# A change to a kernel

A Trainium2 kernel in raw Bass. Each change is traced through the code before it is run; then its result is given, and at the end why.

## The inputs

From the reference program:

~~~python
D_MODEL = 1024
BATCH = 1
SEQ = 512
DEPTH = 1
D_MIX = 2 * D_MODEL
D_ATT = D_MIX // 2
ATT_HEAD_DIM = 64
ATT_HEADS = D_ATT // ATT_HEAD_DIM
ATT_STEPS = 128
DILATIONS = (1, 4, 16)
D_SSM = D_MIX - D_ATT
SSM_HEAD_DIM = 64
SSM_HEADS = D_SSM // SSM_HEAD_DIM
SSM_GROUPS = 2
SSM_STATE = 128
CONV_WIDTH = 4
CHUNK = 128
D_CONV = D_SSM + 2 * SSM_GROUPS * SSM_STATE
D_IN_PROJ = 4 * D_ATT + D_SSM + D_CONV + SSM_HEADS
SPLITS = (D_ATT, 2 * D_ATT, 3 * D_ATT, 4 * D_ATT, 4 * D_ATT + D_SSM, 4 * D_ATT + D_SSM + D_CONV)
NORM_EPS = 1e-5
N_MIXERS = 2
EPS = 1e-6
GDN_QK_HEADS = 8
GDN_V_HEADS = 16
GDN_HEAD_DIM = 128
GDN_CONV = 4
GDN_CHUNK = 64
GDN_QK_W = GDN_QK_HEADS * GDN_HEAD_DIM
GDN_V_W = GDN_V_HEADS * GDN_HEAD_DIM
GDN_CONV_W = 2 * GDN_QK_W + GDN_V_W
GDN_IN = GDN_CONV_W + GDN_V_W + 2 * GDN_V_HEADS
NSA_HEADS = 16
NSA_GROUPS = 4
NSA_HPG = NSA_HEADS // NSA_GROUPS
NSA_HEAD_DIM = 64
NSA_CMP_LEN = 32
NSA_CMP_STRIDE = 16
NSA_SLC_LEN = 64
NSA_TOP_K = 8
def setup_inputs(seed=0):
    out = dict(first_inputs(seed))
    for name, value in second_inputs(seed + 1).items():
        if name != "x":
            out[name + "_2"] = value
    return out
def setup_inputs(seed=0):
    import zlib
    import numpy as np
    out = dict(_drawn_inputs(seed))
    spreads = {}
    factors = {'conv_b': 3.586, 'ada_b_2': 5.19, 'gdn_norm_w_2': 3.151}
    for name, (base, spread) in spreads.items():
        noise = np.random.default_rng([zlib.crc32(name.encode()), seed]).standard_normal(out[name].shape)
        drawn = base * np.exp(spread * noise) if base else spread * noise
        out[name] = jnp.asarray(drawn.astype(out[name].dtype))
    for name, factor in factors.items():
        out[name] = (out[name] * factor).astype(out[name].dtype)
    return out
~~~

## The kernel

This version passes the check below. Parts that the changes do not touch are left out, as marked.

~~~python
from contextlib import ExitStack
import numpy as np
import concourse.bass as bass
from concourse import mybir
F32 = mybir.dt.float32
F32R = mybir.dt.float32r
ALU = mybir.AluOpType
ACT = mybir.ActivationFunctionType
P = 128
SEQ, D_MODEL = 512, 1024
TT = SEQ // P
KT = D_MODEL // P
HALF = KT // 2
COLS = 512
# ... lines 15 to 26 left out
QK_HEADS, V_HEADS = 8, 16
# ... lines 28 to 80 left out
    def wait(self, n=None):
# ... lines 82 to 182 left out
class WeightStream:
# ... lines 184 to 210 left out
    def channels(self, pe, n, par, banks, x_hi, x_lo, banks_free):
        pe.wait_ge(banks_free, n + 1)
        for s in range(2):
            self.wait_unit(pe, s, n)
            for e in range(4):
                for kk in range(HALF):
                    k = HALF * s + kk
                    cols = slice(e * P, (e + 1) * P)
                    mm = three_products(self.nc, banks[:, 4 * par + e, :], self.hi[s][:, kk, cols],
                                        self.lo[s][:, kk, cols], x_hi[:, k, :], x_lo[:, k, :], k == 0, k == KT - 1)
            mm.then_inc(self.units_used, 1)
    def tokens(self, pe, n, par, banks, x_hi, x_lo, banks_free):
        pe.wait_ge(banks_free, n + 1)
        for s in range(2):
            self.wait_unit(pe, s, n)
            for t in range(TT):
                for kk in range(HALF):
                    k = HALF * s + kk
                    rows = slice(t * P, (t + 1) * P)
                    mm = three_products(self.nc, banks[:, 4 * par + t, :], x_hi[:, k, rows], x_lo[:, k, rows],
                                        self.hi[s][:, kk, :], self.lo[s][:, kk, :], k == 0, k == KT - 1)
# ... lines 232 to 285 left out
def projections1(nc, a, ahead, split, raw, masks, small, cond, resid, qk, vals, tok, xbc, dt, adt, bias_in, pool_dmas):
    w_in = a["w_in"][0].rearrange("(k p) c -> p k c", p=P)
    xT = a["xT"].rearrange("(k p) t -> p k t", p=P)
    B_QK, B_V, B_X, B_Z = 4, 2, D_CONV1 // COLS, 4
# ... lines 290 to 292 left out
    with ctx:
# ... lines 294 to 330 left out
        def _(sp):
# ... lines 332 to 355 left out
            with nc.sync.Fori(0, B_Z) as j:
# ... lines 357 to 361 left out
        def _(act):
# ... lines 363 to 412 left out
            for j in range(B_Z):
                if j + 1 < B_Z:
# ... lines 415 to 429 left out
        def _(dve):
# ... lines 431 to 477 left out
            with nc.vector.Fori(N_Z + 1, N_Z + B_Z) as n:
# ... lines 479 to 481 left out
        def _(pe):
# ... lines 483 to 498 left out
            for part in (x_hi, x_lo):
                for e in range(4):
                    for kk in range(HALF):
                        nc.tensor.matmul(ps[:, e, :], w.hi[0][:, kk, e * P:(e + 1) * P], part[:, kk, :],
                                         start=part is x_hi and kk == 0, stop=False, skip_group_check=True)
            w.wait_unit(pe, 0, 0)
            for e in range(4):
                for kk in range(HALF):
                    mm = nc.tensor.matmul(ps[:, e, :], w.lo[0][:, kk, e * P:(e + 1) * P], x_hi[:, kk, :],
# ... lines 508 to 511 left out
            for e in range(4):
                for kk in range(HALF):
                    k = HALF + kk
                    cols = slice(e * P, (e + 1) * P)
                    mm = three_products(nc, ps[:, e, :], w.hi[1][:, kk, cols], w.lo[1][:, kk, cols],
# ... lines 517 to 530 left out
            with nc.tensor.Fori(0, B_Z // 2) as i:
# ... lines 532 to 705 left out
def scan_and_output(nc, a, ahead, wba, wba_in, mix_in, split, raw, att_f, m_g, masks, small, resid, row_f, tok, xbc, dt, adt, modc,
# ... lines 707 to 717 left out
    with ctx:
# ... lines 719 to 797 left out
        def _(pe):
# ... lines 799 to 847 left out
            def unit_tile(u, t, bank, first, last, lows=False):
                s, k0 = u % 2, OUT_UNITS[u][1]
                rows = slice(t * P, (t + 1) * P)
                for kk in range(HALF):
                    if lows:
                        pe.wait_ge(m_lo_ok, k0 + kk + 1)
                    k = slot_of(k0 + kk)
                    mm = three_products(nc, ps[:, bank, :], m_hi[:, k, rows], m_lo[:, k, rows],
                                        w.hi[s][:, kk, :], w.lo[s][:, kk, :], first and kk == 0, last and kk == HALF - 1)
# ... lines 857 to 1193 left out
def second_mixer(nc, a, ahead, wba, wba_in, split, raw, masks, resid, row_f, modc, gain, small, z):
# ... lines 1195 to 1197 left out
    B_CONV, B_Z, N_BA = D_CONV2 // COLS, D_Z2 // COLS, 2 * V_HEADS
    NB, HB = 2, 4
    ctx = Phase(nc, "mixer2")
    with ctx:
# ... lines 1202 to 1249 left out
            h_hi.parts.append(early.enter_context(nc.sbuf_tensor("mixer2_hb_hi", [P, HALF, SEQ], F32R)))
            h_lo.parts.append(early.enter_context(nc.sbuf_tensor("mixer2_hb_lo", [P, HALF, SEQ], F32R)))
        vr_all = sb("vr", [P, 2, 2, TT, P])
        R = sb("R", [P, 2, P])
        w_sb = sb("w_sb", [P, 2, P])
        we = sb("we", [P, 2, P])
        qt = sb("qt", [P, 2, P])
        S = sb("S", [P, 2, P])
        junk = sb("junk", [P, 2, P])
        xn = z[:, :, 0:D_MODEL]
        h = space[:, 0:KT * SEQ].rearrange("p (k t) -> p k t", t=SEQ)
        tiles_out = flat(ring[:]).rearrange("p (e t) -> p e t", t=SEQ)
        PT = ring
        C = resid[:].rearrange("p t (m c) -> p (t m) c", c=P)
        strict, block32 = masks2[:, 0, :], masks2[:, 1, :]
        space_u = space[:, 0:2048].rearrange("p (s m c) -> p s m c", s=2, c=P)
        space_t = space[:, 2048:2048 + 2 * 1056].rearrange("p (s x) -> p s x", s=2)
        U = [space_u[:, s] for s in range(2)]
        KQm = space_u[:, 0, 4:8]
        Cc = flat(space_u[:, 1]).rearrange("p (m c) -> p m c", c=32)
        T, V = (space_t[:, s, 0:1024].rearrange("p (m c) -> p m c", c=P) for s in range(2))
        Cf, Uf = space_t[:, 0], space_t[:, 1]
        steps, E = es[:, 0], es[:, 1]
        O = [flat(es[:, s]).rearrange("p (h c e) -> p h c e", h=2, c=TT) for s in range(2)]
        vr = [vr_all[:, s] for s in range(2)]
        vst = flat(raw[1][:])[:, 0:2 * SEQ].rearrange("p (h t) -> p h t", h=2)
        vr_first = flat(raw[1][:])[:, 2 * SEQ:].rearrange("p (h c e) -> p h c e", h=2, c=TT)
        m_hi, m_lo = h_hi, h_lo
        partial = z[:, :, 0:D_MODEL]
        gated = flat(es[:, 0])
        halves = sums[:, :, 0, :]
        row_g, row_b = flat(Uc[:]), flat(Tc[:])
        diag = space_t[:, 0, 0:D_MODEL]
# ... lines 1283 to 1289 stand in the diff
        xn_ok = sem("xn_ok")
        h_turned = sem("h_turned")
        high_ok = sem("high_ok")
        h_ok = sem("h_ok")
        low_ok = sem("low_ok")
        banks_free = sem("banks_free")
        cw_in = sem("cw_in")
        ba_split = sem("ba_split")
        ba_made = sem("ba_made")
        ba_out = sem("ba_out")
        zeroed = sem("zeroed")
        spilled = [sem(f"spilled{i}") for i in range(2)]
        conv = ConvStream(nc, sem, pre, acc, cw, ps, False)
        beta_step = sem("beta_step")
        g_ok = sem("g_ok")
        zp_made, zp_half, zp_out = sem("zp_made"), sem("zp_half"), sem("zp_out")
        consts_in = sem("consts_in")
        sums_ok, decays_ok = sem("sums_ok"), sem("decays_ok")
        own_s = sem("own_s")
        pool_s = sem("pool_s")
        sel_ok = sem("sel_ok")
        st_in = [sem(f"st_in{i}") for i in range(2)]
        turned = sem("turned")
        sq_ok = sem("sq_ok")
        tok_out = sem("tok_out")
        kk_made = sem("kk_made")
        kk_out = sem("kk_out")
        steps_ok = sem("steps_ok")
        seg_made = sem("seg_made")
        e_ok = sem("e_ok")
        c_ok = sem("c_ok")
        pt_ok = sem("pt_ok")
# ... lines 1322 to 1335 left out
        r_ok, qt_ok = sem("r_ok"), sem("qt_ok")
        w_made, w_ok, o_made, o_ok = (sem(n) for n in ("w_made", "w_ok", "o_made", "o_ok"))
        s_ok = sem("s_ok")
        osq_ok = sem("osq_ok")
        rs_ok = sem("rs_ok")
        heads_out = sem("heads_out")
        z_gated, z_ok = sem("z_gated"), sem("z_ok")
        m_g_in, row_g_in, x_in = sem("m_g_in"), sem("row_g_in"), sem("x_in")
        m_turned, m_hi_ok, m_lo_ok = sem("m_turned"), sem("m_hi_ok"), sem("m_lo_ok")
        wo_in = [sem(f"wo_in{r}") for r in range(2)]
        wo_hi = sem("wo_hi")
        wo_lo = [sem(f"wo_lo{s}") for s in range(3)]
        yp_half, yp_made, yp_out = sem("yp_half"), sem("yp_made"), sem("yp_out")
        b_used = sem("b_used")
        acc_made = sem("acc_made")
        gate_in, gate_made, gate_out = sem("gate_in"), sem("gate_made"), sem("gate_out")
        part_ok = sem("part_ok")
        added, sum_ok, factor_ok, last_ok = sem("added"), sem("sum_ok"), sem("factor_ok"), sem("last_ok")
        out_s = sem("out_s")
        S_COUNT = (0, 1, 3, 5)
        OUT_UNITS = ((0, 0, 0, 0), (1, 0, 4, 0), (0, 0, 0, 1), (1, 1, 4, 1),
                     (0, 0, 8, 0), (1, 0, 12, 0), (0, 0, 8, 1), (2, 1, 12, 1))
        OUT_HI = [w.hi[0], w.hi[1], w3[0]]
        OUT_LO = [w.lo[0], w.lo[1], w3[1]]
        block = ctx.enter_context(nc.Block())
        def out_count(v, place):
            return sum(OUT_UNITS[n][place] == OUT_UNITS[v][place] for n in range(v + 1))
        def out_rest(engine, queue, v):
            slot, r = OUT_UNITS[v][:2]
            queue.wait_ge(wo_hi, v + 1)
            engine.tensor_tensor(OUT_LO[slot][:], raw[r][:], OUT_HI[slot][:], ALU.subtract).then_inc(wo_lo[slot], 1)
        def at(i, per_head, j, k):
            return i * (HB * per_head) + (per_head * j + k)
        def values_of(i, j):
            return vr[j % 2] if i or j else vr_first
        def doubling_parts(j):
            parts = []
            for lv in range(2):
                for kind in ("V", "Z", "T"):
                    if kind == "T" and lv == 1:
                        continue
                    parts += [(kind, lv, grp) for grp in range(2)]
            return parts
        UP, LOW = slice(0, 64), slice(64, P)
        SLOTS = (1, 3, 4, 5, 7, 8, 9, 11, 12, 13)
        def part_at(j, n):
            return doubling_parts(j)[SLOTS.index(n)] if n in SLOTS else None
        def expand_group(engine, j, grp, compact, full, done):
            src = compact[:, 8 * j + 4 * grp:8 * j + 4 * grp + 4, :]
            engine.tensor_tensor(full[:, 4 * grp:4 * grp + 4, :].rearrange("p m (r c) -> p m r c", c=32),
                                 src.unsqueeze(2).broadcast_to([P, 4, 4, 32]),
                                 block32.rearrange("p (r c) -> p r c", c=32).unsqueeze(1).broadcast_to([P, 4, 4, 32]),
                                 ALU.mult).then_inc(done, 1)
        @block.sync
        def _(sp):
            def load(n):
                for s in range(2):
                    w.load(sp, s, n, w_in[:, HALF * s:HALF * (s + 1), n * COLS:(n + 1) * COLS])
            def spill(b):
                sp.wait_ge(conv.conv_done, 2 + 4 * (b + 1))
                sp.dma_start(kept[4 * b:4 * b + 4].rearrange("e p t -> p e t"),
                             tiles_out[:, 4 * (b % 2):4 * (b % 2) + 4, :]).then_inc(spilled[b % 2], 16)
            def stage(i, j):
                for x in range(2):
                    sp.dma_start(st[:, j % 2, x, :], kept[x * QK_HEADS + i * HB + j]).then_inc(st_in[j % 2], 16)
            def stage_v(i, j):
                tile = 2 * QK_HEADS + i * (2 * HB) + 2 * j
                sp.dma_start(vst, kept[tile:tile + 2].rearrange("e p t -> p e t")).then_inc(vst_in, 16)
            def load_out(v):
# ... lines 1405 to 1431 left out
            sp.wait_ge(w.lo_ready, 2 * (B_CONV + B_Z) + 2)
# ... lines 1433 to 1496 left out
        def _(pe):
# ... lines 1498 to 1509 left out
            for s in range(2):
                w.wait_unit(pe, s, 0)
                for e in range(4):
                    for kk in range(HALF):
                        k = HALF * s + kk
                        cols = slice(e * P, (e + 1) * P)
                        if e == 0:
                            if s == 0:
                                turn_x(4 + kk)
                            pe.wait_ge(low_ok, k + 1)
                        mm = three_products(nc, ps[:, e, :], w.hi[s][:, kk, cols], w.lo[s][:, kk, cols],
# ... lines 1521 to 1541 left out
            def z_triple(u, half, kk):
                n, t = divmod(u, TT)
                rows_t = slice(t * P, (t + 1) * P)
                if kk == 0:
                    if half == 0:
                        if 2 <= u < 8 or u >= 14:
                            pe.wait_ge(zp_out, u - 1 if u < 8 else u - 7)
                        elif u == 8:
                            pe.wait_ge(sq_ok, at(0, 8, HB - 1, 8))
                            pe.wait_ge(tok_out, at(0, 1, HB - 1, 1))
                        elif u == 10:
                            pe.wait_ge(kk_out, at(0, 2, HB - 1, 2))
                        elif u == 12:
                            pe.wait_ge(e_ok, at(0, 1, HB - 1, 1))
                    if t == 0:
                        w.wait_unit(pe, half, B_CONV + n)
                k = HALF * half + kk
                mm = three_products(nc, ps[:, Z_BANKS[u], :], h_hi[:, k, rows_t], h_lo[:, k, rows_t],
                                    w.hi[half][:, kk, :], w.lo[half][:, kk, :], k == 0, k == KT - 1)
                if kk == HALF - 1:
                    if half:
                        mm.then_inc(zp_made, 1)
                    elif t == TT - 1:
                        mm.then_inc(zp_half, 1)
            def z_unit(v, half):
                for kk in range(HALF):
                    z_triple(v, half, kk)
            def z_pair(u, half):
                for v in (u, u + 1):
                    z_unit(v, half)
# ... lines 1572 to 1604 left out
            def turn_v(i, j):
# ... lines 1606 to 1610 left out
                else:
                    pe.wait_ge(e_ok, at(1, 1, HB - 1, 1))
                    pe.wait_ge(yp_out, 6)
# ... lines 1614 to 1617 left out
            def double(i, j, kind, lv, grp):
                bank = psZ if kind == "Z" else psA
                q = 2 * lv + grp + 1
                if kind == "V":
                    if lv == 0:
                        pe.wait_ge(tx_ok, at(i, 2, j, grp + 1))
                        if j:
                            pe.wait_ge(v_out, at(i, 4, j - 1, 2 + grp + 1))
                    else:
                        pe.wait_ge(t_out, at(i, 2, j, q - 2))
                elif kind == "Z":
                    pe.wait_ge(v_out, at(i, 4, j, q))
                    if lv == 0:
                        pe.wait_ge(ux_ok, at(i, 2, j, grp + 1))
                        pe.wait_ge(vr_ok, at(i, 2, j, grp + 1))
# ... lines 1633 to 1636 left out
                for c in range(TT):
                    m = 4 * grp + c
                    out = bank[:, grp, c * P:(c + 1) * P]
                    if lv and kind == "V":
                        mm = nc.tensor.matmul(out[LOW, 0:64], C[UP, 8 * j + m, 64:P], T[UP, m, 0:64], start=True, stop=True)
                    elif lv:
                        mm = nc.tensor.matmul(out[UP, 64:P], V[LOW, m, 0:64], U[j % 2][LOW, m, 64:P], start=True, stop=True)
                    elif kind == "V":
                        mm = nc.tensor.matmul(out, C[:, 8 * j + m, :], T[:, m, :], start=True, stop=True)
                    elif kind == "Z":
# ... lines 1647 to 1649 left out
                mm.then_inc({"V": v_made, "Z": z_made, "T": t_made}[kind], 1)
# ... lines 1651 to 1674 left out
                if c < TT - 1:
                    pe.wait_ge(we_ok, at(i, 3, j, c + 1))
                    nc.tensor.matmul(flat(psK[:, 2:4, :]), ktok[:, j, c, :], flat(we[:]), start=True, stop=True)\
                        .then_inc(ds_made, 1)
                fill(4 * c + 2)
                pe.wait_ge(w_ok, at(i, 4, j, c + 1))
                if c:
                    pe.wait_ge(qt_ok, at(i, 6, j, 2 * c))
                elif j or i:
                    pe.wait_ge(o_ok, at(i, 4, j, 0))
                for h in range(2):
                    mm = nc.tensor.matmul(psO[:, 2 + h, :], PT[:, 8 * j + 4 * h + c, :], w_sb[:, h, :], start=True, stop=True)
                mm.then_inc(o_made, 1)
                fill(4 * c + 3)
            def turn_m(e, bank):
                pe.wait_ge(z_ok, 8 * (e // 2 + 1))
                for t in range(TT):
                    tr = nc.tensor.transpose(ps[:, bank, t * P:(t + 1) * P], z[:, t, e * P:(e + 1) * P], ident)
                tr.then_inc(m_turned, 1)
            def y_triple(v, half, kk):
                n, t = divmod(v, TT)
                rows_t = slice(t * P, (t + 1) * P)
                k = HALF * half + kk
                if kk == 0:
                    if half:
                        pe.wait_ge(m_lo_ok, 8)
                    elif v == 0:
                        pe.wait_ge(zp_out, TT * B_Z)
                    elif v == 2:
                        pe.wait_ge(sq_ok, at(1, 8, HB - 1, 8))
                        pe.wait_ge(tok_out, at(1, 1, HB - 1, 1))
# ... lines 1706 to 1712 stand in the diff
                    pe.wait_ge(m_lo_ok, kk + 1)
                mm = three_products(nc, ps[:, Y_BANKS[v], :], m_hi[:, k, rows_t], m_lo[:, k, rows_t],
                                    w.hi[half][:, kk, :], w.lo[half][:, kk, :], k == 0, k == KT - 1)
                if kk == HALF - 1:
                    if half:
                        mm.then_inc(yp_made, 1)
                    elif t == TT - 1:
                        mm.then_inc(yp_half, 1)
            def y_unit(v, half):
                for kk in range(HALF):
                    y_triple(v, half, kk)
            def y_pair(u, half):
                for v in (u, u + 1):
                    y_unit(v, half)
            def out_bank(half, t):
                return (2, 3, 4, 5, 6, 7, 0, 1)[TT * half + t]
            def out_triple(half, k, t):
                v = 4 + 2 * half + (k - 8) // HALF
                slot = OUT_UNITS[v][0]
                rows_t = slice(t * P, (t + 1) * P)
                return three_products(nc, ps[:, out_bank(half, t), :], m_hi[:, k - 8, rows_t], m_lo[:, k - 8, rows_t],
                                      OUT_HI[slot][:, k % HALF, :], OUT_LO[slot][:, k % HALF, :], k == 8, k == 15)
# ... lines 1735 to 1740 stand in the diff
            FIRST = [(8, 0), (9, 0), (10, 0), (8, 1), (9, 1), (11, 0), (10, 1), (11, 1)] +\
                    [(8 + n % HALF, n // HALF) for n in range(2 * HALF, TT * HALF)]
            def last_fill(n):
                if n < 2:
                    for e in (8 + 2 * n, 9 + 2 * n):
                        turn_m(e, e - 6)
                elif n in (2, 4):
                    gate_row(n // 2 - 1)
                if n == 5:
                    pe.wait_ge(wo_lo[0], 3)
                if n >= 5:
                    k, t = FIRST[n - 5]
                    pe.wait_ge(m_lo_ok, 9 + max(k - 8, t))
                    out_triple(0, k, t)
            z_pair(0, 0)
            z_pair(0, 1)
            z_unit(2, 0)
            build(0, 0)
            z_unit(3, 0)
            z_pair(2, 1)
            build(0, 1)
            z_pair(4, 0)
            build(0, 2)
            z_pair(4, 1)
# ... lines 1765 to 1773 stand in the diff
                    y_unit(1, 0)
                    build(1, 1)
                    build(1, 2)
                    pe.wait_ge(e_ok, at(1, 1, 2, 1))
                    turn_m(6, 4)
                    turn_m(7, 5)
                    build(1, 3)
# ... lines 1781 to 1800 stand in the diff
                        if parts:
                            if n == 0:
                                turn_v(i, j + 1)
                            if n in SLOTS:
                                double(i, j + 1, *part_at(j + 1, n))
                        elif i == 0:
                            if n < 2:
                                for e in (2 * n, 2 * n + 1):
                                    turn_m(e, 2 + e)
                            elif n in (5, 6, 7, 9):
                                y_triple(0, 0, (5, 6, 7, 9).index(n))
                            elif n == 10:
                                pe.wait_ge(m_lo_ok, 2)
                                turn_m(4, 2)
                                turn_m(5, 3)
                        else:
                            last_fill(n)
                    for c in range(TT):
                        chunk_products(i, j, c, fill)
            pe.wait_ge(gate_out, 2)
            for e in (12, 13):
                turn_m(e, 13 - e)
            for k, t in FIRST[11:]:
                mm = out_triple(0, k, t)
            mm.then_inc(b_used, 1)
            pe.wait_ge(wo_lo[1], 3)
            pe.wait_ge(m_lo_ok, 14)
            for t in range(TT):
                for k in (12, 13):
                    out_triple(0, k, t)
            for e in (14, 15):
                turn_m(e, 15 - e)
# ... lines 1833 to 1849 left out
        def _(act):
# ... lines 1851 to 1874 left out
            def evacuate_z(u):
                n, t = divmod(u, TT)
                act.wait_ge(zp_made, u + 1)
                nc.scalar.activation(z[:, t, n * COLS:(n + 1) * COLS], ps[:, Z_BANKS[u], :], ACT.Silu).then_inc(zp_out, 1)
            def round_z(n, half):
                act.wait_ge(w.landed[half], (B_CONV + n) * 16)
                if half:
                    act.wait_ge(zp_made, TT * n)
                else:
                    act.wait_ge(zp_half, n)
# ... lines 1885 to 1890 left out
            for b in range(B_CONV):
# ... lines 1892 to 1898 left out
                for pair in range(2):
                    last = b == B_CONV - 1
                    conv.read_and_silu(act, b, b % 2, pair, dst, banks_free, make_decays if last and pair == 0 else None)
                    if last:
                        evacuate_z(pair)
# ... lines 1904 to 1923 left out
            def evacuate(i, j, kind, lv, grp):
                q = 2 * lv + grp + 1
                ms4 = slice(4 * grp, 4 * grp + 4)
                src = psA[:, grp, :].rearrange("p (m c) -> p m c", c=P)
                if kind == "V":
# ... lines 1929 to 1937 left out
                elif kind == "T":
                    act.wait_ge(t_made, at(i, 2, j, q))
                    nc.scalar.activation(T[UP, ms4, 0:64], src[UP, :, 0:64], ACT.Copy).then_inc(t_out, 1)
# ... lines 1941 to 1951 left out
            def round_out(v, done, count):
                slot, r = OUT_UNITS[v][:2]
                act.wait_ge(wo_in[r], 16 * out_count(v, 1))
                act.wait_ge(done, count)
                nc.scalar.activation(OUT_HI[slot][:], raw[r][:], ACT.Copy).then_inc(wo_hi, 1)
            def evacuate_y(u):
                n, t = divmod(u, TT)
                act.wait_ge(yp_made, u + 1)
                nc.scalar.activation(partial[:, t, n * COLS:(n + 1) * COLS], ps[:, Y_BANKS[u], :], ACT.Copy).then_inc(yp_out, 1)
# ... lines 1961 to 1972 left out
                if c:
                    out_squares(i, j, c - 1)
                elif j:
                    out_squares(i, j - 1, TT - 1)
                fill(4 * c + 2)
                fill(4 * c + 3)
            squares(0, 0)
            exps(0, 0)
            round_z(1, 0)
            evacuate_z(2)
            evacuate_z(3)
            round_z(1, 1)
            squares(0, 1)
            compact(0, 0)
            exps(0, 1)
            squares(0, 2)
            compact(0, 1)
            exps(0, 2)
            evacuate_z(4)
            evacuate_z(5)
            round_z(2, 0)
            squares(0, 3)
            compact(0, 2)
            exps(0, 3)
            round_z(2, 1)
            compact(0, 3)
            evacuate_z(6)
            evacuate_z(7)
            evacuate_z(8)
            evacuate_z(9)
            round_z(3, 0)
# ... lines 2004 to 2012 stand in the diff
                    squares(1, 0)
                    act.wait_ge(z_gated, HB)
                    exps(1, 0)
                    squares(1, 1)
                    compact(1, 0)
                    exps(1, 1)
                    squares(1, 2)
                    compact(1, 1)
                    exps(1, 2)
                    for e in (6, 7):
                        high(e, e - 2)
                    squares(1, 3)
                    compact(1, 2)
                    exps(1, 3)
                    compact(1, 3)
                    evacuate_y(0)
                    evacuate_y(1)
                    round_out(2, yp_half, 1)
                    evacuate_y(2)
                    evacuate_y(3)
                    round_out(3, yp_made, TT)
                    evacuate_y(4)
# ... lines 2035 to 2044 stand in the diff
                        if parts:
                            if n in SLOTS:
                                evacuate(i, j + 1, *part_at(j + 1, n))
                            if j == 0 and n == 15:
                                if i == 0:
                                    round_out(1, zp_made, TT * B_Z)
                                else:
                                    round_out(5, yp_made, 2 * TT)
                        elif n in (1, 2, 3):
                            if i == 0 and n == 1:
                                act.wait_ge(m_g_in, 16)
                            for e in ((0, 1), (2,), (3,))[n - 1]:
                                high(8 * i + e, 2 + e)
                            if i and n == 3:
                                gate_out_half(0)
                        elif i == 0 and n == 11:
                            for e in (4, 5):
                                high(e, e - 2)
                        elif i and n == 5:
                            gate_out_half(1)
                    for c in range(TT):
                        chunk_part(i, j, c, fill)
                out_squares(i, HB - 1, TT - 1)
            act.wait_ge(heads_out, NB)
            for e in (12, 13):
                high(e, 13 - e)
            round_out(6, b_used, 1)
            round_out(7, o_made, NB * HB * TT)
            for e in (14, 15):
                high(e, 15 - e)
            for half_n in range(2):
# ... lines 2076 to 2084 left out
        def _(pool):
# ... lines 2086 to 2094 left out
            def expand(i, j, compact, full, done):
                for grp in range(2):
                    if done is tx_ok:
                        pool.wait_ge(v_made, at(i, 4, j - 1, 2 + grp + 1))
                    expand_group(nc.gpsimd, j, grp, compact, full, done)
# ... lines 2100 to 2106 left out
            def heads_z(i, j):
                return z[:, :, (i * HB + j) * 2 * P:(i * HB + j + 1) * 2 * P].rearrange("p c (h e) -> p h c e", h=2)
            def gate_heads(i, j):
                pool.wait_ge(o_ok, at(i, 4, j, 4))
                if i == 0 and j == 0:
                    pool.wait_ge(zp_out, TT * B_Z)
                nc.gpsimd.tensor_tensor(heads_z(i, j), heads_z(i, j), O[j % 2], ALU.mult).then_inc(z_gated, 1)
            def finish(i, j):
                pool.wait_ge(rs_ok, at(i, 1, j, 1))
                pool.wait_ge(z_gated, at(i, 1, j, 1))
                nc.gpsimd.tensor_tensor(heads_z(i, j), heads_z(i, j),
                                        rs[:, j % 2].unsqueeze(3).broadcast_to([P, 2, TT, P]), ALU.mult).then_inc(z_ok, 8)
            def add_partial(t):
                if t:
                    pool.wait_ge(part_ok, 2 * t)
                nc.gpsimd.tensor_tensor(gated, partial[:, t, :], row_b, ALU.mult).then_inc(part_ok, 1)
                pool.wait_ge(part_ok, 2 * t + 1)
                nc.gpsimd.tensor_tensor(resid[:, t, :], resid[:, t, :], gated, ALU.add).then_inc(part_ok, 1)
            def begin(i):
                if i:
                    pool.wait_ge(z_ok, 8 * (HB - 1))
                    pool.wait_ge(z_made, at(0, 4, HB - 1, 4))
                pool.wait_ge(sel_ok, i * 3 + 1)
                log_decay_steps(i, 0)
                nc.gpsimd.memset(Uf, 0.0).then_inc(eye_ok, 1)
                pool.wait_ge(eye_ok, i * 2 + 1)
                nc.gpsimd.memset(Uf.rearrange("p (a b) -> p a b", b=33)[:, :, 0], 1.0).then_inc(eye_ok, 1)
            begin(0)
            for i in range(NB):
                for j in range(HB):
                    if j + 1 < HB:
# ... lines 2138 to 2143 stand in the diff
                pool.wait_ge(uc_ok, i * 2 + 2)
                expand(i, 1, Tc, T, tx_ok)
                expand(i, 1, Uc, U[1], ux_ok)
                out_rest(nc.gpsimd, pool, 4 * i)
                for j in range(HB):
                    if j:
                        gate_heads(i, j - 1)
                        norm_factor(i, j - 1)
                        finish(i, j - 1)
                    if j + 2 < HB:
                        expand(i, j + 2, Tc, T, tx_ok)
                        pool.wait_ge(w_made, at(i, 4, j, 4))
                        expand(i, j + 2, Uc, U[j % 2], ux_ok)
                    if j == 1:
                        out_rest(nc.gpsimd, pool, 4 * i + 1)
                if i == 0:
                    begin(1)
                else:
                    pool.wait_ge(gate_out, 2)
                    pool.wait_ge(x_in, 16)
                    pool.wait_ge(yp_out, 2 * TT)
                    pool.wait_ge(z_ok, 8 * (NB * HB - 1))
                    for t in range(3):
                        add_partial(t)
                gate_heads(i, HB - 1)
                norm_factor(i, HB - 1)
                finish(i, HB - 1)
            add_partial(3)
            out_rest(nc.gpsimd, pool, 7)
            for t in range(TT):
                pool.wait_ge(sum_ok, t + 1)
# ... lines 2175 to 2184 left out
        def _(dve):
# ... lines 2186 to 2277 left out
            def invert_32(i, beside):
                dve.wait_ge(cc_ok, at(i, 4, HB - 1, 4))
                own.did(nc.vector.transpose(Cf[:, 0:1024].rearrange("p (c s) -> p c s", s=32),
                                            Cc.rearrange("p m c -> p c m")))
                dve.wait_ge(eye_ok, i * 2 + 2)
                cd, ud = (f[:, 0:1024].rearrange("p (c s) -> p c s", s=32) for f in (Cf, Uf))
                for s in range(31):
                    if s in beside:
                        beside[s]()
                    later, rows_s = slice(s + 1, 32), s + 1
                    shape = [P, 31 - s, rows_s]
                    t = tmp[:, 0:(31 - s) * rows_s].rearrange("p (c r) -> p c r", r=rows_s)
                    own.wait()
                    own.did(nc.vector.tensor_tensor(t, cd[:, later, s:s + 1].broadcast_to(shape),
                                                    ud[:, s:s + 1, 0:rows_s].broadcast_to(shape), ALU.mult))
                    own.wait()
                    own.did(nc.vector.tensor_tensor(ud[:, later, 0:rows_s], ud[:, later, 0:rows_s], t, ALU.add))
                own.wait()
                blocks = Uf[:, 0:1024].rearrange("p (c s) -> p c s", s=32)
                nc.vector.transpose(Uc[:].rearrange("p m c -> p c m"), blocks).then_inc(uc_ok, 1)
                nc.vector.transpose(Tc[:].rearrange("p m s -> p s m"), blocks.rearrange("p c s -> p s c")).then_inc(uc_ok, 1)
                dve.wait_ge(uc_ok, i * 2 + 2)
                for grp in range(2):
                    expand_group(nc.vector, 0, grp, Tc, T, tx_ok)
            def doubled(i, j, kind, lv, grp):
                if kind == "V" and lv == 0:
                    dve.wait_ge(vt_made, at(i, 1, j, 1))
                    dve.wait_ge(rinv_ok, i + 1)
                    nc.vector.tensor_tensor(values_of(i, j)[:, grp], psZ[:, grp, :].rearrange("p (c e) -> p c e", e=P),
                                            rinv[:, j, :].unsqueeze(2).broadcast_to([P, TT, P]), ALU.mult).then_inc(vr_ok, 1)
                elif kind == "Z":
                    dve.wait_ge(z_made, at(i, 4, j, 2 * lv + grp + 1))
                    if lv:
                        nc.vector.tensor_copy(U[j % 2][UP, 4 * grp:4 * grp + 4, 64:P],
                                              psZ[UP, grp, :].rearrange("p (m c) -> p m c", c=P)[:, :, 64:P]).then_inc(u_ok2, 1)
                        return
                    level = masks2[:, 2, :].bitcast(mybir.dt.int32)
                    nc.vector.copy_predicated(U[j % 2][:, 4 * grp:4 * grp + 4, :], level.unsqueeze(1).broadcast_to([P, 4, P]),
                                              psZ[:, grp, :].rearrange("p (m c) -> p m c", c=P)).then_inc(u_ok2, 1)
# ... lines 2317 to 2342 left out
                        for h in range(2):
                            nc.vector.scalar_tensor_tensor(out=S[:, h, :], in0=S[:, h, :],
                                                           scalar=dsel[:, 2, 2 * j + h, c:c + 1], in1=psK[:, 2 + h, :],
                                                           op0=ALU.mult, op1=ALU.add).then_inc(s_ok, 1)
                    else:
                        nc.vector.tensor_copy(S[:], psK[:, 2:4, :]).then_inc(s_ok, 1)
                fill(4 * c + 2)
                dve.wait_ge(o_made, at(i, 4, j, c + 1))
                out = O[slot][:, :, c, :]
                if c == 0 and j >= 2:
                    dve.wait_ge(z_gated, at(i, 1, j - 2, 1))
                if c:
                    dve.wait_ge(qt_ok, at(i, 6, j, 2 * c))
                    nc.vector.tensor_tensor(out, psO[:, 2:4, :], qt[:], ALU.add).then_inc(o_ok, 1)
                else:
                    nc.vector.tensor_copy(out, psO[:, 2:4, :]).then_inc(o_ok, 1)
                fill(4 * c + 3)
            def low(e, bank):
                dve.wait_ge(m_hi_ok, e + 1)
                nc.vector.scalar_tensor_tensor(out=m_lo[:, e % 8, :], in0=ps[:, bank, :], scalar=m_g[:, e:e + 1],
                                               in1=m_hi[:, e % 8, :], op0=ALU.mult, op1=ALU.subtract).then_inc(m_lo_ok, 1)
            def heads_of(i):
                select_decays(i)
                for j in range(HB):
                    if i == 0 and j == 3:
                        w.rest(nc.vector, dve, 0, B_CONV + 2)
                    scale_kq(i, j)
                    if i == 0 and j == 0:
                        for s in range(2):
                            w.rest(nc.vector, dve, s, B_CONV + 1)
                    if i and j == 2:
                        for e in (6, 7):
# ... lines 2375 to 2381 stand in the diff
                                  21: lambda: w.rest(nc.vector, dve, 1, B_CONV + 3)})
                for kind, lv, grp in doubling_parts(0):
                    doubled(i, 0, kind, lv, grp)
                for j in range(HB):
                    parts = j + 1 < HB
                    def fill(n):
                        if parts:
                            if n in SLOTS:
                                doubled(i, j + 1, *part_at(j + 1, n))
                        elif n in (3, 4, 6, 8):
                            e = (3, 4, 6, 8).index(n)
                            low(8 * i + e, 2 + e)
                        elif i == 0 and n == 5:
                            select(1)
                        elif i and n == 0:
                            nc.vector.tensor_tensor(diag.rearrange("p (k c) -> p k c", c=P),
                                                    ident.unsqueeze(1).broadcast_to([P, KT, P]),
                                                    modc[:, 2 * KT:].unsqueeze(2).broadcast_to([P, KT, P]), ALU.mult)\
                                .then_inc(gate_in, 1)
                    for c in range(TT):
                        chunk_part(i, j, c, fill)
                dve.wait_ge(o_ok, at(i, 4, HB - 1, 4))
                dve.sem_inc(heads_out, 1)
                for e in (12, 13) if i else (4, 5):
                    low(e, 13 - e if i else e - 2)
            for i in range(NB):
                heads_of(i)
            out_rest(nc.vector, dve, 6)
            for e in (14, 15):
                low(e, 15 - e)
            def finish_row(t, halves=1):
                if t == 0:
# ... lines 2414 to 2437 left out
def kernel(**inputs):
# ... lines 2439 to 2443 left out
    def by_channel(v):
        return _np.ascontiguousarray(v.reshape(-1, P).T)
    def taps(w):
        return _np.ascontiguousarray(w.reshape(w.shape[0], -1, P).transpose(2, 1, 0))
    arrays = {
        "x": f["x"][0],
        "xT": _np.ascontiguousarray(f["x"][0].T),
# ... lines 2451 to 2471 left out
    a = {k: nc.dram_tensor("in_" + k, v.shape, F32, kind="ExternalInput").ap() for k, v in arrays.items()}
    a["x1"] = nc.dram_tensor("x1_kept", (SEQ, D_MODEL), F32, kind="Internal").ap()
    a["mod"] = nc.dram_tensor("mod_kept", (P, 2, MOD_COLS), F32, kind="Internal").ap()
    a["qkv"] = nc.dram_tensor("qkv_kept", (D_CONV2 // P, P, SEQ), F32, kind="Internal").ap()
    a["out"] = nc.dram_tensor("out_0", (1, SEQ, D_MODEL), F32, kind="ExternalOutput").ap()[0]
# ... lines 2477 to 2479 left out
~~~

## The check

Each version is built for the chip and then run in the instruction-level simulator with its race detector on. The run must end, and the outputs must be finite and agree with the reference within bounds. A version can fail by a data race, a semaphore race, a deadlock, NaN or inf, wrong values, a read of memory that it has not written, or a refusal by the build. The simulator fills memory that was never written with NaN and refuses most reads of bytes that still belong to an earlier tile.

## Change 1, to the kernel above

~~~diff
--- before.py
+++ after.py
@@ -1283,7 +1283,7 @@
         scratch = [flat(ktok[:].rearrange("p j c e -> p (j c) e"))[:, D_MODEL * n:D_MODEL * (n + 1)] for n in range(2)]
         ps = ctx.psum("ps", [P, 8, COLS])
         Z_BANKS = (0, 1) * 4 + (6, 7, 2, 3, 4, 5, 0, 1)
-        Y_BANKS = (1, 0, 6, 7, 2, 3, 1, 0)
+        Y_BANKS = (1, 0, 6, 7, 2, 3, 0, 1)
         psA, psZ = ps[:, 2:4, :], ps[:, 4:6, :]
         psK, psO, psW = (ps[:, b, :].rearrange("p (n c) -> p n c", c=P) for b in (0, 6, 7))
         x1_out = sem("x1_out")
@@ -1706,7 +1706,7 @@
                     elif v == 4:
                         pe.wait_ge(kk_out, at(1, 2, HB - 1, 2))
                     elif v >= 6:
-                        pe.wait_ge(yp_out, v - 5)
+                        pe.wait_ge(yp_out, 2)
                     if t == 0:
                         pe.wait_ge(wo_lo[half], n + 1)
                 if v == 0 and half == 0:
@@ -1735,6 +1735,8 @@
             def gate_row(b):
                 if b:
                     pe.wait_ge(gate_out, b)
+                else:
+                    pe.wait_ge(yp_out, 2 * TT)
                 pe.wait_ge(gate_in, 1)
                 nc.tensor.matmul(ps[:, 1, :], ones, diag[:, b * COLS:(b + 1) * COLS], start=True, stop=True)\
                     .then_inc(gate_made, 1)
@@ -1765,9 +1767,13 @@
             z_pair(6, 0)
             build(0, 3)
             z_pair(6, 1)
-            for u in (8, 10, 12, 14):
+            for u in (8, 10):
                 z_pair(u, 0)
                 z_pair(u, 1)
+            z_pair(12, 0)
+            z_pair(14, 0)
+            z_pair(12, 1)
+            z_unit(14, 1)
             for i in range(NB):
                 if i:
                     build(1, 0)
@@ -1781,20 +1787,31 @@
                     y_pair(0, 1)
                     y_pair(2, 0)
                     y_pair(2, 1)
-                    for u in (4, 6):
-                        y_pair(u, 0)
-                        y_pair(u, 1)
+                    y_pair(4, 0)
+                    y_pair(6, 0)
+                    y_pair(4, 1)
+                    y_unit(6, 1)
                 pe.wait_ge(sq_ok, at(i, 8, HB - 1, 8))
                 pe.wait_ge(tok_out, at(i, 1, HB - 1, 1))
                 pe.wait_ge(kk_out, at(i, 2, HB - 1, 2))
                 pe.wait_ge(pt_ok, at(i, 1, HB - 1, 1))
                 turn_v(i, 0)
+                def last_triple(kk):
+                    if i == 0:
+                        z_triple(TT * B_Z - 1, 1, kk)
+                    else:
+                        y_triple(2 * TT - 1, 1, kk)
+                last_triple(0)
+                last_triple(1)
                 for kind, lv, grp in doubling_parts(0):
                     double(i, 0, kind, lv, grp)
+                    if kind == "T" and grp == 0:
+                        last_triple(2)
+                last_triple(3)
                 if i == 0:
                     pe.wait_ge(zp_out, TT * B_Z - 1)
                 else:
-                    pe.wait_ge(yp_out, 2 * TT)
+                    pe.wait_ge(yp_out, 2 * TT - 1)
                 for j in range(HB):
                     parts = j + 1 < HB
                     def fill(n):
@@ -2004,9 +2021,10 @@
             evacuate_z(10)
             evacuate_z(11)
             round_z(3, 1)
-            for u in range(12, 16):
-                evacuate_z(u)
-            round_out(0, zp_made, TT * B_Z)
+            evacuate_z(12)
+            evacuate_z(13)
+            round_out(0, zp_half, B_Z)
+            evacuate_z(14)
             for i in range(NB):
                 if i:
                     act.wait_ge(heads_out, i)
@@ -2035,10 +2053,13 @@
                     evacuate_y(5)
                     round_out(4, yp_half, 2)
                     evacuate_y(6)
-                    evacuate_y(7)
                 act.wait_ge(scales_ok, i * 3 + 3)
                 for kind, lv, grp in doubling_parts(0):
                     evacuate(i, 0, kind, lv, grp)
+                if i:
+                    evacuate_y(2 * TT - 1)
+                else:
+                    evacuate_z(TT * B_Z - 1)
                 for j in range(HB):
                     parts = j + 1 < HB
                     def fill(n):
@@ -2138,6 +2159,8 @@
                         log_decay_steps(i, j + 1)
                 pool.wait_ge(kss_ok, at(i, 1, HB - 1, 1))
                 nc.gpsimd.tensor_tensor(flat(rinv[:]), flat(kss[:]), half[:, 0, :], ALU.pow).then_inc(rinv_ok, 1)
+                if i:
+                    out_rest(nc.gpsimd, pool, 3)
                 pool.wait_ge(uc_ok, i * 2 + 1)
                 pool.wait_ge(pt_ok, at(i, 1, HB - 1, 1))
                 expand(i, 0, Uc, U[0], ux_ok)
@@ -2375,7 +2398,7 @@
                             low(e, e - 2)
                 factors(i)
                 if i:
-                    invert_32(i, {9: lambda: out_rest(nc.vector, dve, 2), 13: lambda: out_rest(nc.vector, dve, 3)})
+                    invert_32(i, {9: lambda: out_rest(nc.vector, dve, 2)})
                 else:
                     w.rest(nc.vector, dve, 1, B_CONV + 2)
                     invert_32(i, {15: lambda: w.rest(nc.vector, dve, 0, B_CONV + 3),
~~~

### Trace

1. The hunks, in order.
 - `Y_BANKS` swaps its last two entries: v6 to bank 0, v7 to bank 1.
 - `y_triple` for v>=6 waits `yp_out` 2 rather than v-5.
 - `gate_row(0)` (bank 1) gains a `yp_out` 8 wait.
 - The PE z tail becomes (12,0), (14,0), (12,1), then unit 14 half 1. Unit 15 half 1 is deferred.
 - The y tail is reordered the same way, with unit 7 half 1 deferred. `last_triple(0)` and `(1)` follow `turn_v(i, 0)`, `(2)` follows T group 0, `(3)` follows the doubling. The bank 0 wait for i=1 drops to `yp_out` 7.
 - ACT: `round_out(0)` waits `zp_half` 4. The evacuations of z15 and y7 move after the doubling evacuations.
 - Pool gains `out_rest(3)` at i=1, after `rinv`. DVE loses its `out_rest(3)`.

2. Z banks. u=12..15 map to 4, 5, 0, 1, so four open groups sit in four different banks and no start flag touches another group. u=14 waits `zp_out` 7 (u=6 held bank 0) and u=15 waits 8 (u=7 held bank 1). Both are half-0 waits and both counts are evacuated before.

3. Y banks. v=4..7 map to 2, 3, 0, 1. Bank 0 was v1 and bank 1 was v0, and `yp_out` 2 means both are out. It is needed at half 0 only, where the line stands.

4. Does deferring unit 15 leave bank 1 in conflict? psA is banks 2-3, psZ 4-5, psK 0, psO 6, psW 7. The j loop at i=0 waits `zp_out` 15, so bank 0 (u=14) is read out, and bank 1 has no user until y0, which waits `zp_out` 16. At i=1, `yp_out` 7 covers v6 in bank 0, and `gate_row(0)` waits 8 before bank 1. The bank 0 wait matches the swapped table.

5. Counts. ACT waits `zp_made` 13 and 14, then `zp_half` 4, then `zp_made` 15. PE gives `zp_half` 4 at u=15 half 0, before (12,1), so ACT never waits on something behind itself. u=15 gives `zp_made` 16 at `last_triple(3)`, before its evacuation and before `round_out(1, zp_made, 16)`. `last_triple(2)` runs once, since lv 1 has no T part: kk 0, 1, 2, 3 each occur once.

6. Weight slots. `round_out(0)` writes `w.hi[0]`. After `zp_half` 4 no z half-0 product remains, and pool's rest waits `wo_hi` 1. `w.hi[1]` is overwritten only after `zp_made` 16, later after `yp_made` 4 and 8. The deferred triples count into those values, so their weights stay put.

7. Pool's `out_rest(3)`: raw[1] minus `OUT_HI[1]` into `OUT_LO[1]`, all SBUF, legal for Pool. It waits `wo_hi` 4, which ACT raises after `wo_in[1]` and `yp_made` 4. Does it close a cycle? PE needs `wo_lo[1]` 2 only at y4 half 1, and `yp_made` 4 comes from y0..y3, which need unit 1's rest (pool, i=0) and earlier DVE work. Nothing printed ahead of `round_out(3)` needs pool's later expansions. Increments of `wo_lo[1]` now all come from pool, in order 1, 3, 5. No cycle is visible. The load guarding raw[1] reuse is left out.

8. What do the deferred triples read? `last_triple(kk)` reads slots k = 4+kk of `h_hi`/`h_lo` (at i=1 under the names `m_hi`/`m_lo`). Those slots are the appended parts: `h_hi.parts.append(early.enter_context(nc.sbuf_tensor("mixer2_hb_hi", [P, HALF, SEQ], F32R)))`. That line is nested one level inside the `with ctx` body, on a stack called `early`, and the following `vr_all = sb("vr", ...)` is back outside. The opening line is left out, but the form is that of a scope that ends there, so that vr, R, w_sb and the rest take the freed bytes.
 Sizes: hb_hi is 4*512*4 = 8192 B and hb_lo 8192 B. vr is 2*2*4*128*4 = 8192 B, and six [P,2,128] tiles add 6144 B. So vr[0] falls on hi slots 4, 5, vr[1] on hi slots 6, 7, and the small tiles on the lo slots.

9. Test of that layout against the printed schedule. `high(4)` and `high(5)` run inside i=0, j=3 at n=11, when vr[0] (j=2) is dead and vr[1] is live. `high(6)` and `high(7)` come only after `heads_out`. `low(4)` and `low(5)` come only after `o_ok` of the last head, when R, w_sb, qt and S are finished. The timing fits this overlay.

10. i=0: who writes vr while unit 15 is pending? `values_of(0, 0)` is `vr_first`, in raw[1], not vr. vr[1] is written for j=1 after `turn_v(0, 1)`, issued in the j loop behind `last_triple(3)`. PE matmuls finish in program order, by the Trainium skill's TensorE page, so `vt_made` for j=1 follows the triple. This trip is ordered.

11. i=1: `values_of(1, 0)` is `vr[j % 2] if i or j else vr_first`, so vr[0], the bytes of hi slots 4 and 5. The DVE line is `dve.wait_ge(vt_made, at(i, 1, j, 1))`, value 5, plus `rinv_ok` 2, then the write of `values_of(1, 0)[:, grp]` for grp 0 and 1. `turn_v(1, 0)` makes `vt_made` 5. In the new order PE issues `turn_v(1, 0)` first, then `last_triple(0)` and `last_triple(1)`, which read `m_hi[:, 4, ...]` and `m_hi[:, 5, ...]`.
 Before the change, `y_pair(6, 1)` stood ahead of `turn_v`, so `vt_made` 5 covered those reads.

12. Is there another edge from the triples to DVE? The preceding DVE work is `invert_32`, whose waits are `cc_ok`, `eye_ok`, `own` and `uc_ok`, plus `out_rest(2)`, which waits `wo_hi` 3. None is raised after the triples. The V product's `v_made` and the Z wait on `vr_ok` run from DVE toward PE or come after the write. `yp_made` 8 comes later still and goes to ACT. So DVE may write vr[0] while TensorE still streams slots 4 and 5. The long inversion may often make DVE late, but that is timing and not order. `last_triple(2)` and `(3)` read slots 6 and 7, under vr[1], whose next write follows `turn_v(1, 1)`: ordered.

13. Weighing. Banks, counts, weight slots and the pool move close. The one open place is the write of vr[0] at i=1 against the reads of `m_hi` slots 4 and 5 by the deferred y7 triples. It rests on the overlay inferred in steps 8 and 9, whose scope line is left out. The likely result is a reported data race in SBUF in the second half of the heads.

Verdict before the run: it fails with a data race (chance of passing: 24 in 100).

### Result

The version failed with a data race.

~~~text
RaceCondition: Single-core race (core 0)
WRITE(mixer2_vr) without proper synchronization with prior op READ(mixer2_hb_hi) which is PE instruction #4150, but this WRITE is only synchronized with PE instructions through #4148.
Prior Instruction I-6741 :  PE Matmult out=[dt.float32@mixer2_ps_set+512:[[4096, 128], [1, 512]]] in=[dt.float32r@w_lo1_set:[[2048, 128], [1, 512]], dt.float32r@mixer2_hb_hi_set+384:[[2048, 128], [1, 128]]] start_tensor_calc=False stop_tensor_calc=False tile_size=(128, 128) tile_position=(0, 0) 
Current Instruction I-9720 : DVE TensorTensor wait:S[mixer2_rinv_ok]>=2 out=[dt.float32@mixer2_vr_set:[[2048, 128], [1, 512]]] in=[dt.float32@mixer2_ps_set+2048:[[4096, 128], [1, 512]], dt.float32@mixer2_rinv_set:[[16, 128], [1, 4], [0, 128]]] op=AluOpType.mult  update:S[mixer2_vr_ok]++1
~~~

## Trying a fix

Step 11 found this fault: DVE I-9720 writes vr[0] (`mixer2_vr_set`) while PE instruction #4150, in `last_triple(0)`, may still read `mixer2_hb_hi_set+384`; DVE is ordered only through #4148. Both early triples must precede `turn_v(i, 0)`, whose `vt_made` DVE already awaits.

~~~diff
--- before.py
+++ after.py
@@ -1796,5 +1796,4 @@
                 pe.wait_ge(kk_out, at(i, 2, HB - 1, 2))
                 pe.wait_ge(pt_ok, at(i, 1, HB - 1, 1))
-                turn_v(i, 0)
                 def last_triple(kk):
                     if i == 0:
@@ -1804,4 +1803,5 @@
                 last_triple(0)
                 last_triple(1)
+                turn_v(i, 0)
                 for kind, lv, grp in doubling_parts(0):
                     double(i, 0, kind, lv, grp)
~~~

TensorE finishes in program order, so `vt_made` 5 now covers the reads of slots 4 and 5. Slots 6 and 7 stay ahead of `turn_v(1, 1)`, which guards vr[1]. No semaphore count changes, and neither moved triple waits on anything that `turn_v(i, 0)` yields. The remaining risk is a hidden race: small tiles likely lie over the low slots, and their writers at the first chunk are partly left out, as are the loads into raw[1]. Chance of passing: 84 in 100.

The patched version passed the check.

The run confirms that no reported race is left with both triples ahead of `turn_v(i, 0)`; the patched version was not run on a chip. The patch cures the fault. "Both early triples must precede" is too strong: a DVE wait on `v_made` 17 before the write at i=1, j=0 would also order it. Given up is the overlap of those triples with the DVE scaling, also at i=0, where `vr_first` needs no such order.

## Why change 1 failed

The rule is the checker's: a write must be ordered after earlier reads of its bytes. Before the change `y_pair(6, 1)` stood ahead of `turn_v(1, 0)`, and matmuls complete in order by the Trainium skill's TensorE page, so `vt_made` covered the reads.

The result on a chip could be wrong: the architecture page of the Trainium skill calls unsynchronised access a real hazard. Whether DVE arrives that early was not measured.

The trace in hindsight. Steps 11 and 12 decided it, and their conclusion holds. One clause of step 12 is wrong in its reason: `v_made` is raised by PE, behind `last_triple(1)`, so it does not run from DVE toward PE, and nothing places it after the write. It gave no order only because no printed DVE line waits on it before the write.

Steps 8 and 9 inferred the overlay although the line opening `early` is left out; the message bears it out for `mixer2_vr` and `mixer2_hb_hi`. Recounted: vr is 8192 B, vr[0] 4096 B, two slots of 2048 B; group 0 is 2048 B and meets slot 4.

There is one gap: step 8 put six tiles, 6144 B, on the lo slots, but no step tested their writes against the deferred reads of `h_lo`/`m_lo`. The patched version keeps `last_triple(2)` and `last_triple(3)` behind `turn_v(i, 0)`, and no race was reported there. The guard on `raw[1]` that step 7 could not see is likewise kept and passed.

To carry over. When a late read is moved behind the instruction whose semaphore released its buffer, find every later write to those bytes, those through an overlaying tensor included, and check that it is still ordered after the moved read, directly or through other waits, in every outer trip.
